# A change to a kernel

A Trainium2 kernel in Tile for eight cores. Each change is traced through the code before it is run; then its result is given, and at the end why.

## The inputs

From the reference program:

~~~python
D_MODEL = 1024
BATCH = 1
SEQ = 1024
DEPTH = 1
HEAD_DIM = 64
MIX_WIDTH = D_MODEL
ATTN_WIDTH = MIX_WIDTH // 2
FOURIER_WIDTH = MIX_WIDTH - ATTN_WIDTH
N_FOURIER_GROUPS = FOURIER_WIDTH // HEAD_DIM
N_Q_HEADS = ATTN_WIDTH // HEAD_DIM
Q_PER_KV = 4
N_KV_HEADS = N_Q_HEADS // Q_PER_KV
KV_WIDTH = N_KV_HEADS * HEAD_DIM
IN_PROJ_WIDTH = FOURIER_WIDTH + ATTN_WIDTH + 2 * KV_WIDTH
WINDOW = 128
BLOCK = 128
N_BUCKETS = 32
MAX_DISTANCE = 128
N_EXPERTS = 16
CAPACITY_FACTOR = 2
D_EXPERT = 1024
N_ADA = 6
EPS = 1e-6
kernel_name = "hybrid_fourier_window_gqa_ec_moe_block"
_drawn_inputs = setup_float32
def setup_float32(seed: int = 0) -> dict:
    key = jax.random.key(0)
    ks = jax.random.split(key, 18)
    f32 = jnp.float32
    nrm = lambda k, shape, s: jax.random.normal(k, shape, f32) * s
    L, D = DEPTH, D_MODEL
    return {
        "x": nrm(ks[0], (BATCH, SEQ, D), 1.0),
        "c": nrm(ks[1], (BATCH, D), 1.0),
        "rel_bias": nrm(ks[2], (N_BUCKETS, N_Q_HEADS), 0.5),
        "w_ada": nrm(ks[3], (L, D, N_ADA * D), 0.5 * D ** -0.5),
        "b_ada": nrm(ks[4], (L, N_ADA * D), 0.02),
        "norm_mix_g": 1.0 + nrm(ks[5], (L, D), 0.02),
        "norm_ffn_g": 1.0 + nrm(ks[6], (L, D), 0.02),
        "w_in": nrm(ks[7], (L, D, IN_PROJ_WIDTH), D ** -0.5),
        "w_fourier": nrm(ks[8], (L, N_FOURIER_GROUPS, HEAD_DIM, HEAD_DIM), HEAD_DIM ** -0.5),
        "b_fourier": nrm(ks[9], (L, N_FOURIER_GROUPS, HEAD_DIM), 0.02),
        "q_norm_g": 1.0 + nrm(ks[10], (L, HEAD_DIM), 0.02),
        "k_norm_g": 1.0 + nrm(ks[11], (L, HEAD_DIM), 0.02),
        "sink": nrm(ks[12], (L, N_Q_HEADS), 1.0),
        "w_out": nrm(ks[13], (L, MIX_WIDTH, D), MIX_WIDTH ** -0.5),
        "w_router": nrm(ks[14], (L, D, N_EXPERTS), D ** -0.5),
        "w_gate": nrm(ks[15], (L, N_EXPERTS, D, D_EXPERT), D ** -0.5),
        "w_up": nrm(ks[16], (L, N_EXPERTS, D, D_EXPERT), D ** -0.5),
        "w_down": nrm(ks[17], (L, N_EXPERTS, D_EXPERT, D), D_EXPERT ** -0.5),
    }
def setup_float32(seed=0):
    import zlib
    import numpy as np
    out = dict(_drawn_inputs(seed))
    spreads = {}
    factors = {'rel_bias': 4.848,
     'b_ada': 3.583,
     'norm_mix_g': 8.0,
     'norm_ffn_g': 8.0,
     'b_fourier': 8.0,
     'q_norm_g': 8.0,
     'k_norm_g': 8.0,
     'sink': 8.0}
    for name, (base, spread) in spreads.items():
        noise = np.random.default_rng([zlib.crc32(name.encode()), seed]).standard_normal(out[name].shape)
        drawn = base * np.exp(spread * noise) if base else spread * noise
        out[name] = __import__('jax').numpy.asarray(drawn.astype(out[name].dtype))
    for name, factor in factors.items():
        out[name] = (out[name] * factor).astype(out[name].dtype)
    return out
def setup_inputs():
    return {k: jnp.asarray(v).astype(jnp.bfloat16) for k, v in setup_float32(0).items()}
~~~

## The kernel

This version passes the check below. Parts that the changes do not touch are left out, as marked.

~~~python
import numpy as np
from concourse import bass, mybir
A = mybir.AluOpType
AF = mybir.ActivationFunctionType
AX = mybir.AxisListType
BF = mybir.dt.bfloat16
F16 = mybir.dt.float16
F32 = mybir.dt.float32
ALL8 = ("core_a", "core_b", "hbm")
NEG = -1e30
EPS = 1e-6
SYNC = mybir.DependencyInfo(mybir.DependencyClass.Sync, mybir.DependencyReason.DATA)
I32 = mybir.dt.int32
GROUP = [list(range(8))]
def input_shard_spec():
    return {
        "w_ada": (None, None, ALL8),
        "b_ada": (None, ALL8),
        "w_gate": (None, ALL8, None, None),
        "w_up": (None, ALL8, None, None),
        "w_down": (None, ALL8, None, None),
    }
# ... lines 23 to 51 left out
def kernel(tc, ins, outs):
# ... lines 53 to 59 left out
    scr = nc.dram_tensor("bias_rows", [8, 512], BF)
    V, S, G, T, Y = nc.vector, nc.scalar, nc.gpsimd, nc.tensor, nc.sync
    def after(later, earlier):
        tc.add_manual_dep(later.ins, earlier.ins.name, SYNC, reason="keep the DMA engines free for an exchange")
        return later
    order = tc.manual_schedule(engines={mybir.EngineType.PE, mybir.EngineType.SP, mybir.EngineType.DVE, mybir.EngineType.Activation, mybir.EngineType.Pool})
    with tc.sbuf_pool(name="keep", bufs=1) as keep, tc.psum_pool(name="ps", bufs=4) as pp, \
            tc.psum_pool(name="pt", bufs=2) as ptt, tc.psum_pool(name="ph", bufs=2) as phh, order:
        def bank(dt=F32):
            return pp.tile([128, 512 if dt == F32 else 1024], dt, name="ps")
        def tbank(dt=F32):
            return ptt.tile([128, 512 if dt == F32 else 1024], dt, name="pt")
        def hbank(dt=F32):
            return phh.tile([128, 512 if dt == F32 else 1024], dt, name="ph")
        wg = [keep.tile([128, 8, 1024], BF, name=f"wg{e}") for e in range(2)]
        wu = [keep.tile([128, 8, 1024], BF, name="wu0"), None]
        xn_all = [keep.tile([128, 8, 256], F16, name=f"xn_all{c}") for c in range(4)]
        x1 = keep.tile([128, 1024], F32, name="x1")
        g2b = keep.tile([128, 1024], F32, name="g2b")
        aff_r = keep.tile([128, 8, 3], F32, name="aff_r")
        mod_all = keep.tile([128, 8, 6], F32, name="mod_all")
        u_all = keep.tile([128, 8, 512], F16, name="u_all")
        G2 = keep.tile([128, 8], F32, name="G2")
        mod16 = keep.tile([128, 48], F16, name="mod16")
        id16 = keep.tile([128, 128], F16, name="id16")
        idbf = keep.tile([128, 128], BF, name="idbf")
        id32 = keep.tile([128, 128], F32, name="id32")
        flip = keep.tile([128, 128], BF, name="flip")
        iota = keep.tile([128, 128], F16, name="iota")
        pidx = keep.tile([128, 1], F32, name="pidx")
        eps = keep.tile([128, 1], F32, name="eps")
        ones16 = keep.tile([128, 8], F16, name="ones16")
        half16 = keep.tile([128, 1], F16, name="half16")
        code = keep.tile([128, 8, 2], I32, name="code")
        mod = mod_all[:].rearrange("p r j -> p (r j)")
        def diag_like(t, pattern_step, base, op, cm):
            V.memset(t[:], 1.0)
            G.affine_select(out=t[:], in_=t[:], compare_op=op, fill=0.0, base=base,
                            pattern=[[pattern_step, 128]], channel_multiplier=cm)
        one_cm = tc.sbuf_pool(name="one", bufs=1)
        rot_cm = tc.sbuf_pool(name="rot", bufs=3)
        with tc.collective(replica_groups=GROUP, shared_outs=[mod_all[:], u_all[:], aff_r[:]] + [t[:] for t in xn_all], sems=7) as cc, \
                one_cm as one, rot_cm as rot:
            c8 = one.tile([128, 8], BF, name="c8")
            S.dma_start(out=c8[:], in_=ins["c"][0].rearrange("(p k) -> p k", p=128))
            wada = one.tile([128, 8, 768], BF, name="wada")
# ... lines 106 to 110 left out
            bada = one.tile([1, 768], BF, name="bada")
            S.dma_start(out=bada[:], in_=ins["b_ada"][:, :])
            rb = one.tile([33, 8], BF, name="rb")
            V.memset(rb[32:33], NEG)
            S.dma_start(out=rb[0:32], in_=ins["rel_bias"][:, :])
            oh = one.tile([33, 512], F16, name="oh")
            S.dma_start(out=oh[:], in_=oh_d[:, :])
            xt = one.tile([128, 3, 1024], BF, name="xt")
# ... lines 119 to 122 left out
            small = one.tile([32, 128], BF, name="small")
            V.memset(small[:], 0.0)
            brow = one.tile([8, 512], BF, name="brow")
# ... lines 126 to 140 left out
            def rsqrt(dst, src, scale):
                S.activation(out=dst, in_=src, func=AF.Ln, scale=scale, bias=eps[:])
                S.activation(out=dst, in_=dst, func=AF.Exp, scale=-0.5)
            ce = one.tile([128, 8], F32, name="ce")
# ... lines 145 to 148 left out
            ca = one.tile([128, 8], F16, name="ca")
# ... lines 150 to 154 left out
            mps = hbank()
            def modulate(ks):
                for k in ks:
                    for j in range(6):
                        T.matmul(mps[:, j:j + 1], lhsT=wada[:, k, j * 128:j * 128 + 128], rhs=ca[:, k:k + 1],
                                 start=(k == 0 and j == 0), stop=False, skip_group_check=True)
            modulate(range(4))
            xss = one.tile([128, 3], F32, name="xss")
            xrs = one.tile([128, 3], F32, name="xrs")
            dg = one.tile([128, 3, 128], F16, name="dg")
            xnT = one.tile([128, 8, 384], F16, name="xnT")
            hT = one.tile([128, 8, 384], F16, name="hT")
            def norm(t):
                junk = rot.tile([128, 1024], BF, name="junk")
                if t:
                    S.activation(out=junk[:], in_=xt[:, t], func=AF.Square, accum_out=xss[:, t:t + 1])
                else:
                    V.scalar_tensor_tensor(out=junk[:], in0=xt[:, t], scalar=1.0, in1=xt[:, t], op0=A.mult, op1=A.mult, accum_out=xss[:, t:t + 1])
            def factor(t):
                rsqrt(xrs[:, t:t + 1], xss[:, t:t + 1], 1.0 / 1024)
                V.tensor_scalar(out=dg[:, t], in0=id16[:], scalar1=xrs[:, t:t + 1], scalar2=None, op0=A.mult)
            def turn_x(t):
                for half in range(2):
                    tps = bank()
                    for i in range(4):
                        d = half * 4 + i
                        T.matmul(tps[:, i * 128:(i + 1) * 128], lhsT=xt[:, t, d * 128:(d + 1) * 128], rhs=dg[:, t], start=True, stop=True)
                    dst = xnT[:, half * 4:half * 4 + 4, t * 128:(t + 1) * 128]
                    if half == 0:
                        V.tensor_copy(dst, tps[:].rearrange("p (a b) -> p a b", a=4))
                    else:
                        S.copy(dst, tps[:].rearrange("p (a b) -> p a b", a=4))
# ... lines 187 to 197 left out
            mod_me = one.tile([128, 6], F32, name="mod_me")
# ... lines 199 to 202 left out
            win = one.tile([128, 8, 1280], BF, name="win")
            w_in = ins["w_in"][0].rearrange("(k p) e -> p k e", p=128)
            dc = one.tile([128, 256], F16, name="dc")
            Y.dma_start(out=dc[:], in_=dc_d[:, :])
            wf = one.tile([128, 4, 128], BF, name="wf")
            V.memset(wf[:], 0.0)
# ... lines 209 to 214 left out
            bias = one.tile([128, 8, 384], BF, name="bias")
            Y.dma_start(out=bias[:], in_=bass.AP(scr[:, :].tensor, 0, [[1, 128], [512, 8], [1, 384]]))
            sink = one.tile([128, 8], BF, name="sink")
            Y.dma_start(out=sink[:], in_=ins["sink"][0].partition_broadcast(128))
            edge = one.tile([128, 2], F32, name="edge")
            Y.dma_start(out=edge[:], in_=edge_d[bass.ds(pid, 1), :].to_broadcast([128, 2]))
            Y.dma_start(out=win[:, :, 0:512], in_=w_in[:, :, 0:512])
            wr = one.tile([128, 8, 16], BF, name="wr")
            Y.dma_start(out=wr[:], in_=ins["w_router"][0].rearrange("(k p) e -> p k e", p=128))
            cs = one.tile([128, 8, 256], F16, name="cs")
# ... lines 225 to 227 left out
            vec = one.tile([128, 32], F32, name="vec")
            V.tensor_copy(vec[:], sps[:, 0:32])
            qk_g = one.tile([128, 1], F32, name="qk_g")
            V.scalar_tensor_tensor(out=qk_g[:], in0=vec[:, 20:21], scalar=0.125, in1=vec[:, 21:22], op0=A.mult, op1=A.mult)
            ab = one.tile([128, 4, 256], F16, name="ab")
# ... lines 233 to 238 left out
            G1 = one.tile([128, 8], F32, name="G1")
# ... lines 240 to 247 left out
            v_sb = one.tile([128, 3, 128], F16, name="v_sb")
            kT = one.tile([128, 384], F16, name="kT")
            kss = one.tile([128, 14], F32, name="kss")
            kn = one.tile([128, 3, 128], F16, name="kn")
# ... lines 252 to 257 left out
            sqk = one.tile([128, 3, 128], F32, name="sqk")
            sqq = one.tile([128, 512], F32, name="sqq")
            u_me = one.tile([128, 512], F16, name="u_me")
# ... lines 261 to 270 left out
            for d in range(8):
                T.matmul(qps[:], lhsT=hT[:, d, 128:256], rhs=win[:, d, 512:1024], start=(d == 0), stop=(d == 7))
            ktp = tbank(F16)
            for t in range(3):
                T.transpose(ktp[:, t * 128:(t + 1) * 128], kn[:, t], id16[:])
            S.copy(kT[:], ktp[:, 0:384])
# ... lines 277 to 281 left out
            qpair = one.tile([128, 4, 2, 64], F16, name="qpair")
# ... lines 283 to 285 left out
            for b, n in ((0, 2), (1, 1)):
                S.copy(v_sb[:, 2 * b:2 * b + n], ksrc[b][:, 0:n, 128:256])
            inc = cc.remote_dma_broadcast_einops(u_all[:], u_me[:], remote_sem=cc.sems[1], repeat="R p c -> S p R c")
            cc.wait_inc(cc.sems[1], inc, acquire=[u_all[:]])
            wout = one.tile([128, 8, 1024], BF, name="wout")
# ... lines 291 to 296 left out
            qT = one.tile([128, 4, 128], F16, name="qT")
# ... lines 298 to 301 left out
            mx = one.tile([128, 8], F32, name="mx")
            nm = one.tile([128, 8], F32, name="nm")
            den = one.tile([128, 8], F32, name="den")
            yps = hbank()
            prs, lpss = {}, {}
            yT = one.tile([128, 8, 128], F16, name="yT")
            cu = one.tile([128, 4, 256], F16, name="cu")
            gates = {}
            def spread(h):
                lpss[h] = bank()
                T.matmul(lpss[h][:, 0:384], lhsT=flip[:], rhs=bias[:, h], start=True, stop=False)
            def logits(h):
                kv, i = h // 4, h % 4
                lo = slice(64 * kv, 64 * kv + 64)
                lps = lpss.pop(h)
                T.matmul(lps[:, 0:384], lhsT=qT[lo, i], rhs=kT[lo, :], start=False, stop=True)
                gates[h] = V.tensor_reduce(out=mx[:, h:h + 1], in_=lps[:, 0:384], op=A.max, axis=AX.X)
                V.tensor_scalar(out=nm[:, h:h + 1], in0=mx[:, h:h + 1], scalar1=sink[:, h:h + 1], scalar2=-1.0, op0=A.max, op1=A.mult)
                prs[h] = rot.tile([128, 384], F16, name="pr", bufs=5)
                S.activation(out=prs[h][:], in_=lps[:, 0:384], func=AF.Exp, bias=nm[:, h:h + 1], accum_out=den[:, h:h + 1])
            def weigh(h):
                kv = h // 4
                lo = slice(64 * kv, 64 * kv + 64)
                ptp = tbank(F16)
                for t in range(3):
                    T.transpose(ptp[:, t * 128:(t + 1) * 128], prs[h][:, t * 128:(t + 1) * 128], id16[:])
                pT = rot.tile([128, 384], F16, name="pT", bufs=4)
                if h % 2:
                    S.copy(pT[:], ptp[:, 0:384])
                else:
                    V.tensor_copy(pT[:], ptp[:, 0:384])
                return pT, lo
            def mix(h, pT, lo):
                for t in range(3):
                    T.matmul(yps[:, h * 64:(h + 1) * 64], lhsT=pT[:, t * 128:(t + 1) * 128], rhs=v_sb[:, t, lo], start=(t == 0), stop=(t == 2))
            dbanks = {}
            def fourier(ct):
                if ct % 2 == 0:
                    dbanks[ct // 2] = hbank()
                dps = dbanks[ct // 2][:, (ct % 2) * 256:(ct % 2) * 256 + 256]
                for r in range(8):
                    T.matmul(dps, lhsT=u_all[:, r, ct * 128:(ct + 1) * 128], rhs=cs[:, r], start=(r == 0), stop=(r == 7))
                if ct % 2:
                    S.copy(cu[:, ct - 1:ct + 1], dbanks[ct // 2][:].rearrange("p (a b) -> p a b", a=2))
            held = {}
            for h in range(2):
                spread(h)
            for h in range(13):
# ... lines 350 to 353 left out
                if 0 <= h - 3 < 8:
# ... lines 355 to 359 left out
            g1b = one.tile([128, 1024], F32, name="g1b")
            def across(dst, base, copy):
                for half in range(2):
                    gps = bank()
                    for i in range(4):
                        col = base + half * 4 + i
                        T.matmul(gps[:, i * 128:(i + 1) * 128], lhsT=mod16[:, col:col + 1].to_broadcast([128, 128]), rhs=id16[:], start=True, stop=True)
                    copy(dst[:, half * 512:(half + 1) * 512], gps[:])
            across(g1b, 16, S.copy)
            wrs = one.tile([128, 8, 16], F16, name="wrs")
            V.tensor_tensor(out=wrs[:], in0=wr[:], in1=G2[:].unsqueeze(2).to_broadcast([128, 8, 16]), op=A.mult)
            bps2 = tbank()
            for d in range(8):
                T.matmul(bps2[:, 0:16], lhsT=mod16[:, 24 + d:25 + d].to_broadcast([128, 128]), rhs=wr[:, d], start=(d == 0), stop=(d == 7))
            rbase = one.tile([128, 16], F32, name="rbase")
            V.tensor_copy(rbase[:], bps2[:, 0:16])
            sk = one.tile([128, 8], F32, name="sk")
            V.tensor_tensor(out=sk[:], in0=sink[:], in1=nm[:], op=A.add)
            S.activation(out=sk[:], in_=sk[:], func=AF.Exp)
            V.tensor_tensor(out=den[:], in0=den[:], in1=sk[:], op=A.add)
            V.reciprocal(den[:], den[:])
            ya = one.tile([128, 512], F16, name="ya")
# ... lines 382 to 389 left out
            ytp = tbank(F16)
            for i in range(4):
                T.transpose(ytp[:, i * 128:(i + 1) * 128], ya[:, i * 128:(i + 1) * 128], id16[:])
            S.copy(yT[:, 4:8], ytp[:, 0:512].rearrange("p (i q) -> p i q", i=4))
            xss2 = one.tile([128, 4], F32, name="xss2")
            x1h = one.tile([128, 1024], F16, name="x1h")
            xtp = tbank(F16)
            xn2T = one.tile([128, 1024], F16, name="xn2T")
            rps = hbank()
            def send(c):
                inc = cc.remote_dma_broadcast_einops(xn_all[c][:], x1h[:, c * 256:(c + 1) * 256], remote_sem=cc.sems[3 + c], repeat="R p c -> S p R c")
                cc.wait_inc(cc.sems[3 + c], inc, acquire=[xn_all[c][:]])
            def turn(c):
                for d in (2 * c, 2 * c + 1):
                    T.transpose(xtp[:, d * 128:(d + 1) * 128], x1h[:, d * 128:(d + 1) * 128], id16[:])
                if c % 2:
                    sl = slice((c - 1) * 256, (c + 1) * 256)
                    V.tensor_copy(xn2T[:, sl], xtp[:, sl])
            for c in range(4):
                sl = slice(c * 256, c * 256 + 256)
                ops = bank()
                for ct in (0, 1, 2, 3, 4, 5, 6, 7):
                    T.matmul(ops[:, 0:256], lhsT=yT[:, ct], rhs=wout[:, ct, sl], start=(ct == 0), stop=(ct == 7))
# ... lines 413 to 415 left out
                junk = rot.tile([128, 1024], BF, name="junk")
# ... lines 417 to 424 left out
            ss2 = one.tile([128, 1], F32, name="ss2")
            eps2 = one.tile([128, 1], F32, name="eps2")
# ... lines 427 to 430 left out
            rmx = one.tile([128, 1], F32, name="rmx")
            rsum = one.tile([128, 1], F32, name="rsum")
            lg = one.tile([128, 16], F32, name="lg")
            aff = one.tile([128, 16], F32, name="aff")
            pay = one.tile([128, 8, 3], F32, name="pay")
# ... lines 436 to 440 left out
            V.reciprocal(rsum[:], rsum[:])
# ... lines 442 to 446 left out
        with tc.sbuf_pool(name="two", bufs=1, reuse_waits="tile") as two, tc.sbuf_pool(name="rot2", bufs=3, reuse_waits="tile") as rot2:
            masks = [two.tile([128, 1024], F16, name=f"mask{i}") for i in range(8)]
            key = two.tile([128, 8, 2], F32, name="key")
            key1 = two.tile([128, 8, 2], F32, name="key1")
# ... lines 451 to 453 left out
            rinv = two.tile([128, 8], F32, name="rinv")
            wt = two.tile([128, 8, 2], F16, name="wt")
            V.reciprocal(rinv[:], aff_r[:, :, 2])
            V.tensor_tensor(out=wt[:], in0=aff_r[:, :, 0:2], in1=rinv[:].unsqueeze(2).to_broadcast([128, 8, 2]), op=A.mult)
            arow = [two.tile([128, 1024], F32, name=f"arow{e}") for e in range(2)]
            aps = []
            for e in range(2):
                for half in range(2):
                    aps.append(bank())
                    for i in range(4):
                        R = half * 4 + i
                        T.transpose(aps[-1][:, i * 128:(i + 1) * 128], key1[:, R, e:e + 1].to_broadcast([128, 128]), id32[:])
            def fill(e):
                V.tensor_copy(arow[e][:, 0:512], aps[2 * e][:])
                S.copy(arow[e][:, 512:1024], aps[2 * e + 1][:])
            wd = [two.tile([128, 8, 1024], BF, name=f"wd{e}") for e in range(2)]
            wu[1] = two.tile([128, 8, 1024], BF, name="wu1")
# ... lines 471 to 474 left out
            widths = (256, 256, 256, 128, 128)
            cols = [slice(sum(widths[:c]), sum(widths[:c + 1])) for c in range(5)]
# ... lines 477 to 481 left out
            first = True
            def count(lhs, col, weight):
                nonlocal first
                T.matmul(rkp[:, col:col + 1], lhsT=lhs, rhs=weight, start=first, stop=False, skip_group_check=True)
                first = False
            warm = tbank()
            def keep_warm():
                T.matmul(warm[:], lhsT=idbf[:], rhs=idbf[:].unsqueeze(1).to_broadcast([128, 4, 128]), start=True, stop=True)
# ... lines 490 to 496 left out
            for e, R in tiles:
# ... lines 498 to 505 left out
                    (V if w == "V" else G).tensor_scalar(out=m[:], in0=arow[e][:], scalar1=key[:, R, e:e + 1], scalar2=None, op0=A.is_lt)
                for J in range(8):
                    count(m[:, J * 128:(J + 1) * 128], e * 8 + J, half16[:] if w == "S" else ones16[:, 0:1])
                keep_warm()
            rank = two.tile([128, 2, 8], F32, name="rank")
            for e in range(2):
                V.tensor_scalar(out=rank[:, e], in0=rkp[:, e * 8:e * 8 + 8], scalar1=64.0 * split[e].count("S"), scalar2=None, op0=A.add)
            pick = two.tile([128, 8, 2, 128], F16, name="pick")
# ... lines 514 to 516 left out
            xT = two.tile([128, 8, 256], F16, name="xT")
            gbank = [bank() for _ in range(4)]
            def gather(J, d):
                T.matmul(gbank[d // 2][:, (d % 2) * 256:(d % 2) * 256 + 256], lhsT=xn_all[d // 2][:, J, (d % 2) * 128:(d % 2) * 128 + 128],
                         rhs=pick[:, J].rearrange("p e s -> p (e s)"), start=(J == 0 and d % 2 == 0), stop=(J == 7), skip_group_check=True)
# ... lines 522 to 534 left out
            wps = hbank()
# ... lines 536 to 538 left out
            wsl = two.tile([128, 2], F32, name="wsl")
            V.tensor_copy(wsl[:], wps[:, 0:2])
            act = [two.tile([128, 8, 128], BF, name=f"act{e}") for e in range(2)]
            def project(w, e, half):
                ps = bank()
                for i in range(4):
                    f = half * 4 + i
                    for d in range(8):
                        T.matmul(ps[:, i * 128:(i + 1) * 128], lhsT=w[e][:, d, f * 128:(f + 1) * 128], rhs=xT[:, d, e * 128:(e + 1) * 128], start=(d == 0), stop=(d == 7))
                return ps
            pT = [two.tile([128, 1024], BF, name=f"pickT{e}") for e in range(2)]
            for e in range(2):
                sgs = []
                for half in range(2):
                    gp = project(wg, e, half)
                    sg = rot2.tile([128, 512], F32, name="sg")
                    S.activation(out=sg[:], in_=gp[:], func=AF.Silu)
                    sgs.append(sg)
                for half in range(2):
                    rps2 = tbank()
                    for i in range(4):
                        J = half * 4 + i
                        T.transpose(rps2[:, i * 128:(i + 1) * 128], rank[:, e, J:J + 1].to_broadcast([128, 128]), id32[:])
                    sl = slice(half * 512, half * 512 + 512)
                    V.tensor_scalar(out=pT[e][:, sl], in0=rps2[:], scalar1=pidx[:], scalar2=None, op0=A.is_equal)
# ... lines 564 to 566 left out
            across(g2b, 40, S.copy)
            n_c = len(cols)
            recv_t = keep.tile([128, 8192], BF, name="wg0")
            out_t = keep.tile([128, 8192], BF, name="wu0")
            recvs = [recv_t[:, 8 * sl.start:8 * sl.stop].rearrange("p (r c) -> p r c", r=8) for sl in cols]
            out_all = [out_t[:, 8 * sl.start:8 * sl.stop].rearrange("p (r c) -> p r c", r=8) for sl in cols]
            with tc.collective(replica_groups=GROUP, shared_outs=recvs + out_all, sems=2 * n_c) as cc:
                def down(c):
                    sl, w = cols[c], widths[c]
                    yp = bank()
                    ysb = rot2.tile([128, 2, 256], BF, name="ysb")
                    for e in range(2):
                        for f in range(8):
                            T.matmul(yp[:, e * w:(e + 1) * w], lhsT=act[e][:, f], rhs=wd[e][:, f, sl], start=(f == 0), stop=(f == 7))
                    S.activation(out=ysb[:, 0, 0:w], in_=yp[:, 0:w], func=AF.Copy, scale=wsl[:, 0:1])
                    V.tensor_scalar(out=ysb[:, 1, 0:w], in0=yp[:, w:2 * w], scalar1=wsl[:, 1:2], scalar2=None, op0=A.mult)
                    part = two.tile([128, 8, w], BF, name=f"part{c}")
                    per = 512 // w
                    for jj in range(8 // per):
                        pps = bank() if jj % 2 else tbank()
                        for k in range(per):
                            J = jj * per + k
                            for e in range(2):
                                T.matmul(pps[:, k * w:(k + 1) * w], lhsT=pT[e][:, J * 128:(J + 1) * 128], rhs=ysb[:, e, 0:w], start=(e == 0), stop=(e == 1))
                        dst = part[:, per * jj:per * jj + per].rearrange("p a b -> p (a b)")
                        if jj % 4 == 1:
                            V.tensor_copy(dst, pps[:])
                        else:
                            S.copy(dst, pps[:])
                    inc = cc.remote_dma_broadcast_einops(recvs[c], part[:], remote_sem=cc.sems[c], rearrange="R p S c -> S p R c")
                    cc.wait_inc(cc.sems[c], inc, acquire=[recvs[c]])
                def finish(c, on_pe):
                    sl, w = cols[c], widths[c]
                    tmp = rot2.tile([128, 256], F32, name="tmp")
                    fin = rot2.tile([128, 256], BF, name="fin")
                    if on_pe:
                        fps = hbank()
                        for R in range(8):
                            T.matmul(fps[:, 0:w], lhsT=idbf[:], rhs=recvs[c][:, R], start=(R == 0), stop=(R == 7))
                        total = fps[:, 0:w]
                    else:
                        half = rot2.tile([128, 4, 256], F32, name="half", bufs=1)
                        V.tensor_tensor(out=half[:, :, 0:w], in0=recvs[c][:, 0:4], in1=recvs[c][:, 4:8], op=A.add)
                        V.tensor_tensor(out=half[:, 0:2, 0:w], in0=half[:, 0:2, 0:w], in1=half[:, 2:4, 0:w], op=A.add)
                        V.tensor_tensor(out=half[:, 0, 0:w], in0=half[:, 0, 0:w], in1=half[:, 1, 0:w], op=A.add)
                        total = half[:, 0, 0:w]
                    V.tensor_tensor(out=tmp[:, 0:w], in0=total, in1=g2b[:, sl], op=A.mult)
                    V.tensor_tensor(out=fin[:, 0:w], in0=tmp[:, 0:w], in1=x1[:, sl], op=A.add)
                    inc = cc.remote_dma_broadcast_einops(out_all[c], fin[:, 0:w], remote_sem=cc.sems[n_c + c], repeat="R p c -> S p R c")
                    cc.wait_inc(cc.sems[n_c + c], inc, acquire=[out_all[c]])
                    Y.dma_start(out=out[0].rearrange("(r p) c -> p r c", p=128)[:, :, sl], in_=out_all[c])
                down(0)
                down(1)
                finish(0, False)
                down(2)
                finish(1, False)
                down(3)
                finish(2, False)
                down(4)
                finish(3, True)
                finish(4, True)
~~~

## The check

Each version is built for the chip and then run in the instruction-level simulator with its race detector on. The run must end, and the outputs must be finite and agree with the reference within bounds. A version can fail by a data race, a semaphore race, a deadlock, NaN or inf, wrong values, a read of memory that it has not written, or a refusal by the build. The simulator fills memory that was never written with NaN and refuses most reads of bytes that still belong to an earlier tile. Tile gives a tile its slot at its first write; tiles of one tag take their slots in the order in which the code first writes them, while other ready work may be reordered; a deadlock over slots is found when the kernel is built. The race detector takes semaphore waits and drains, with what follows from them, as order. Queue order serves between TensorE's matmuls and transposes, except in the row-tile case below; on another engine it does not order a compute instruction's write after an earlier compute instruction's read, whatever the distance. It also counts as data races, when nothing orders them, two engines on one PSUM bank and 32-partition quadrant, reads included; two matmuls from different row tiles of one tiling mode into one bank and quadrant; and two Pool instructions in which different Q7 cores both read or both write the same 16 partitions, the cores being counted from each operand's start partition. A wait on an engine's compute instruction covers its earlier compute instructions. Most reads of SBUF or PSUM bytes last written under another tensor's name are refused, padding included.

## Change 1, to the kernel above

~~~diff
--- before.py
+++ after.py
@@ -138,6 +138,10 @@
             G.dma_start(out=small[16:20], in_=ins["b_fourier"][0].rearrange("(k g) d -> k (g d)", g=2))
             for row, name in ((20, "q_norm_g"), (21, "k_norm_g")):
                 G.dma_start(out=small[row:row + 1].rearrange("o (h c) -> o h c", h=2), in_=ins[name][:, :].unsqueeze(1).to_broadcast([1, 2, 64]))
+            wf = one.tile([128, 4, 128], BF, name="wf")
+            V.memset(wf[:], 0.0)
+            def keep_warm(where, n=512):
+                T.matmul(where[:, 0:n], lhsT=idbf[:], rhs=idbf[:].unsqueeze(1).to_broadcast([128, 4, 128])[:, 0:n // 128], start=True, stop=True)
             def rsqrt(dst, src, scale):
                 S.activation(out=dst, in_=src, func=AF.Ln, scale=scale, bias=eps[:])
                 S.activation(out=dst, in_=dst, func=AF.Exp, scale=-0.5)
@@ -204,16 +208,14 @@
             w_in = ins["w_in"][0].rearrange("(k p) e -> p k e", p=128)
             dc = one.tile([128, 256], F16, name="dc")
             Y.dma_start(out=dc[:], in_=dc_d[:, :])
-            wf = one.tile([128, 4, 128], BF, name="wf")
-            V.memset(wf[:], 0.0)
             for h in range(2):
                 Y.dma_start(out=wf[64 * h:64 * h + 64, :, 64 * h:64 * h + 64],
                             in_=ins["w_fourier"][0].rearrange("(k g) c d -> g c k d", g=2)[h])
             Y.dma_start(out=win[:, :, 1024:1280], in_=w_in[:, :, 1024:1280])
             Y.dma_start(out=win[:, 0:4, 512:1024], in_=w_in[:, 0:4, 512:1024])
             after(Y.dma_start(out=win[:, 4:8, 512:1024], in_=w_in[:, 4:8, 512:1024]), gate1)
-            bias = one.tile([128, 8, 384], BF, name="bias")
-            Y.dma_start(out=bias[:], in_=bass.AP(scr[:, :].tensor, 0, [[1, 128], [512, 8], [1, 384]]))
+            bias = one.tile([128, 8, 386], BF, name="bias")
+            Y.dma_start(out=bias[:, :, 0:384], in_=bass.AP(scr[:, :].tensor, 0, [[1, 128], [512, 8], [1, 384]]))
             sink = one.tile([128, 8], BF, name="sink")
             Y.dma_start(out=sink[:], in_=ins["sink"][0].partition_broadcast(128))
             edge = one.tile([128, 2], F32, name="edge")
@@ -236,6 +238,9 @@
                     T.matmul(fps[:, c * 256:c * 256 + 128], lhsT=dc[:, 0:128], rhs=wf[:, ct + c], start=True, stop=True)
                     T.matmul(fps[:, c * 256 + 128:c * 256 + 256], lhsT=dc[:, 128:256], rhs=wf[:, ct + c], start=True, stop=True)
                 V.tensor_copy(ab[:, ct:ct + 2].rearrange("p a b -> p (a b)"), fps[:])
+            wps0 = tbank()
+            for _ in range(6):
+                keep_warm(wps0)
             G1 = one.tile([128, 8], F32, name="G1")
             V.scalar_tensor_tensor(out=G1[:], in0=mod[:, 8:16], scalar=1.0, in1=vec[:, 0:8], op0=A.add, op1=A.mult)
             for d in range(8):
@@ -246,7 +251,7 @@
             V.scalar_tensor_tensor(out=G2[:], in0=mod[:, 32:40], scalar=1.0, in1=vec[:, 8:16], op0=A.add, op1=A.mult)
             V.tensor_copy(mod16[:], mod)
             v_sb = one.tile([128, 3, 128], F16, name="v_sb")
-            kT = one.tile([128, 384], F16, name="kT")
+            kT = one.tile([128, 386], F16, name="kT")
             kss = one.tile([128, 14], F32, name="kss")
             kn = one.tile([128, 3, 128], F16, name="kn")
             kbank = [bank(), bank()]
@@ -268,12 +273,16 @@
                                 in1=kss[:, 4 * b:4 * b + 2 * n].rearrange("p (t h) -> p t h", t=n).unsqueeze(3).to_broadcast([128, n, 2, 64]), op=A.mult)
             V.tensor_scalar(out=bias[:, :, 0:128], in0=bias[:, :, 0:128], scalar1=edge[:, 0:1], scalar2=None, op0=A.add)
             V.tensor_scalar(out=bias[:, :, 256:384], in0=bias[:, :, 256:384], scalar1=edge[:, 1:2], scalar2=None, op0=A.add)
+            V.tensor_copy(bias[:, :, 384], sink[:])
+            V.memset(kT[:, 384:386], 0.0)
             for d in range(8):
                 T.matmul(qps[:], lhsT=hT[:, d, 128:256], rhs=win[:, d, 512:1024], start=(d == 0), stop=(d == 7))
+            for b, n in ((0, 2), (1, 1)):
+                S.copy(v_sb[:, 2 * b:2 * b + n], ksrc[b][:, 0:n, 128:256])
             ktp = tbank(F16)
             for t in range(3):
                 T.transpose(ktp[:, t * 128:(t + 1) * 128], kn[:, t], id16[:])
-            S.copy(kT[:], ktp[:, 0:384])
+            S.copy(kT[:, 0:384], ktp[:, 0:384])
             S.square(sqq[:], qps[:])
             V.tensor_reduce(out=kss[:, 6:14], in_=sqq[:].rearrange("p (h c) -> p h c", h=8), op=A.add, axis=AX.X)
             rsqrt(kss[:, 6:14], kss[:, 6:14], 1.0 / 64)
@@ -283,8 +292,6 @@
             V.tensor_tensor(out=qpair[:].rearrange("p i k c -> p k i c"), in0=qps[:].rearrange("p (k i c) -> p k i c", k=2, i=4),
                             in1=kss[:, 6:14].rearrange("p (k i) -> p k i", k=2).unsqueeze(3).to_broadcast([128, 2, 4, 64]), op=A.mult)
             gate2 = S.copy(u_me[:], ups[:])
-            for b, n in ((0, 2), (1, 1)):
-                S.copy(v_sb[:, 2 * b:2 * b + n], ksrc[b][:, 0:n, 128:256])
             inc = cc.remote_dma_broadcast_einops(u_all[:], u_me[:], remote_sem=cc.sems[1], repeat="R p c -> S p R c")
             cc.wait_inc(cc.sems[1], inc, acquire=[u_all[:]])
             wout = one.tile([128, 8, 1024], BF, name="wout")
@@ -299,26 +306,23 @@
             for i in range(4):
                 T.transpose(qtp[:, i * 128:(i + 1) * 128], qpair[:, i].rearrange("p k c -> p (k c)"), id16[:])
             V.tensor_scalar(out=qT[:], in0=qtp[:, 0:512].rearrange("p (i q) -> p i q", i=4), scalar1=qk_g[:], scalar2=None, op0=A.mult)
-            mx = one.tile([128, 8], F32, name="mx")
             nm = one.tile([128, 8], F32, name="nm")
             den = one.tile([128, 8], F32, name="den")
             yps = hbank()
             prs, lpss = {}, {}
             yT = one.tile([128, 8, 128], F16, name="yT")
             cu = one.tile([128, 4, 256], F16, name="cu")
-            gates = {}
             def spread(h):
                 lpss[h] = bank()
-                T.matmul(lpss[h][:, 0:384], lhsT=flip[:], rhs=bias[:, h], start=True, stop=False)
+                T.matmul(lpss[h][:, 0:386], lhsT=flip[:], rhs=bias[:, h], start=True, stop=False)
             def logits(h):
                 kv, i = h // 4, h % 4
                 lo = slice(64 * kv, 64 * kv + 64)
                 lps = lpss.pop(h)
-                T.matmul(lps[:, 0:384], lhsT=qT[lo, i], rhs=kT[lo, :], start=False, stop=True)
-                gates[h] = V.tensor_reduce(out=mx[:, h:h + 1], in_=lps[:, 0:384], op=A.max, axis=AX.X)
-                V.tensor_scalar(out=nm[:, h:h + 1], in0=mx[:, h:h + 1], scalar1=sink[:, h:h + 1], scalar2=-1.0, op0=A.max, op1=A.mult)
-                prs[h] = rot.tile([128, 384], F16, name="pr", bufs=5)
-                S.activation(out=prs[h][:], in_=lps[:, 0:384], func=AF.Exp, bias=nm[:, h:h + 1], accum_out=den[:, h:h + 1])
+                T.matmul(lps[:, 0:386], lhsT=qT[lo, i], rhs=kT[lo, :], start=False, stop=True)
+                V.tensor_reduce(out=nm[:, h:h + 1], in_=lps[:, 0:385], op=A.max, axis=AX.X, negate=True)
+                prs[h] = rot.tile([128, 386], F16, name="pr", bufs=5)
+                S.activation(out=prs[h][:, 0:385], in_=lps[:, 0:385], func=AF.Exp, bias=nm[:, h:h + 1], accum_out=den[:, h:h + 1])
             def weigh(h):
                 kv = h // 4
                 lo = slice(64 * kv, 64 * kv + 64)
@@ -343,6 +347,14 @@
                     T.matmul(dps, lhsT=u_all[:, r, ct * 128:(ct + 1) * 128], rhs=cs[:, r], start=(r == 0), stop=(r == 7))
                 if ct % 2:
                     S.copy(cu[:, ct - 1:ct + 1], dbanks[ct // 2][:].rearrange("p (a b) -> p a b", a=2))
+            g1b = one.tile([128, 1024], F32, name="g1b")
+            rbase = one.tile([128, 16], F32, name="rbase")
+            wrs = one.tile([128, 8, 16], F16, name="wrs")
+            def across(dst, base, half, where, copy):
+                for i in range(4):
+                    col = base + half * 4 + i
+                    T.matmul(where[:, i * 128:(i + 1) * 128], lhsT=mod16[:, col:col + 1].to_broadcast([128, 128]), rhs=id16[:], start=True, stop=True)
+                copy(dst[:, half * 512:(half + 1) * 512], where[:])
             held = {}
             for h in range(2):
                 spread(h)
@@ -351,32 +363,19 @@
                     logits(h)
                 if h + 2 < 8:
                     spread(h + 2)
+                if h in (1, 3):
+                    across(g1b, 16, h // 2, hbank(), S.copy)
+                if h == 5:
+                    bps2 = hbank()
+                    for d in range(8):
+                        T.matmul(bps2[:, 0:16], lhsT=mod16[:, 24 + d:25 + d].to_broadcast([128, 128]), rhs=wr[:, d], start=(d == 0), stop=(d == 7))
+                    V.tensor_copy(rbase[:], bps2[:, 0:16])
                 if 0 <= h - 3 < 8:
                     held[h - 3] = weigh(h - 3)
                 if 0 <= h - 5 < 8:
                     mix(h - 5, *held[h - 5])
                 if h in (6, 7, 8, 9):
                     fourier(h - 6)
-            g1b = one.tile([128, 1024], F32, name="g1b")
-            def across(dst, base, copy):
-                for half in range(2):
-                    gps = bank()
-                    for i in range(4):
-                        col = base + half * 4 + i
-                        T.matmul(gps[:, i * 128:(i + 1) * 128], lhsT=mod16[:, col:col + 1].to_broadcast([128, 128]), rhs=id16[:], start=True, stop=True)
-                    copy(dst[:, half * 512:(half + 1) * 512], gps[:])
-            across(g1b, 16, S.copy)
-            wrs = one.tile([128, 8, 16], F16, name="wrs")
-            V.tensor_tensor(out=wrs[:], in0=wr[:], in1=G2[:].unsqueeze(2).to_broadcast([128, 8, 16]), op=A.mult)
-            bps2 = tbank()
-            for d in range(8):
-                T.matmul(bps2[:, 0:16], lhsT=mod16[:, 24 + d:25 + d].to_broadcast([128, 128]), rhs=wr[:, d], start=(d == 0), stop=(d == 7))
-            rbase = one.tile([128, 16], F32, name="rbase")
-            V.tensor_copy(rbase[:], bps2[:, 0:16])
-            sk = one.tile([128, 8], F32, name="sk")
-            V.tensor_tensor(out=sk[:], in0=sink[:], in1=nm[:], op=A.add)
-            S.activation(out=sk[:], in_=sk[:], func=AF.Exp)
-            V.tensor_tensor(out=den[:], in0=den[:], in1=sk[:], op=A.add)
             V.reciprocal(den[:], den[:])
             ya = one.tile([128, 512], F16, name="ya")
             V.tensor_tensor(out=ya[:].rearrange("p (h c) -> p h c", h=8), in0=yps[:].rearrange("p (h c) -> p h c", h=8),
@@ -387,10 +386,7 @@
                 T.matmul(yfp, lhsT=ab[:, ct, 0:128], rhs=cu[:, ct, 0:128], start=True, stop=False)
                 T.matmul(yfp, lhsT=ab[:, ct, 128:256], rhs=cu[:, ct, 128:256], start=False, stop=True)
             V.tensor_tensor(out=yT[:, 0:4], in0=fps[:].rearrange("p (a b) -> p a b", a=4), in1=vec[:, 16:20].unsqueeze(2).to_broadcast([128, 4, 128]), op=A.add)
-            ytp = tbank(F16)
-            for i in range(4):
-                T.transpose(ytp[:, i * 128:(i + 1) * 128], ya[:, i * 128:(i + 1) * 128], id16[:])
-            S.copy(yT[:, 4:8], ytp[:, 0:512].rearrange("p (i q) -> p i q", i=4))
+            V.tensor_tensor(out=wrs[:], in0=wr[:], in1=G2[:].unsqueeze(2).to_broadcast([128, 8, 16]), op=A.mult)
             xss2 = one.tile([128, 4], F32, name="xss2")
             x1h = one.tile([128, 1024], F16, name="x1h")
             xtp = tbank(F16)
@@ -405,11 +401,19 @@
                 if c % 2:
                     sl = slice((c - 1) * 256, (c + 1) * 256)
                     V.tensor_copy(xn2T[:, sl], xtp[:, sl])
+            opss = [bank() for _ in range(4)]
+            for c in range(4):
+                for ct in range(4):
+                    T.matmul(opss[c][:, 0:256], lhsT=yT[:, ct], rhs=wout[:, ct, c * 256:c * 256 + 256], start=(ct == 0), stop=False)
+            ytp = tbank(F16)
+            for i in range(4):
+                T.transpose(ytp[:, i * 128:(i + 1) * 128], ya[:, i * 128:(i + 1) * 128], id16[:])
+            S.copy(yT[:, 4:8], ytp[:, 0:512].rearrange("p (i q) -> p i q", i=4))
             for c in range(4):
                 sl = slice(c * 256, c * 256 + 256)
-                ops = bank()
-                for ct in (0, 1, 2, 3, 4, 5, 6, 7):
-                    T.matmul(ops[:, 0:256], lhsT=yT[:, ct], rhs=wout[:, ct, sl], start=(ct == 0), stop=(ct == 7))
+                ops = opss[c]
+                for ct in (4, 5, 6, 7):
+                    T.matmul(ops[:, 0:256], lhsT=yT[:, ct], rhs=wout[:, ct, sl], start=False, stop=(ct == 7))
                 V.tensor_tensor(out=x1[:, sl], in0=ops[:, 0:256], in1=g1b[:, sl], op=A.mult)
                 V.tensor_tensor(out=x1[:, sl], in0=x1[:, sl], in1=xt[:, 1, sl], op=A.add)
                 S.activation(out=x1h[:, sl], in_=x1[:, sl], func=AF.Copy, scale=xrs[:, 1:2])
@@ -422,6 +426,7 @@
             turn(3)
             for d in range(8):
                 T.matmul(rps[:, 0:16], lhsT=xn2T[:, d * 128:(d + 1) * 128], rhs=wrs[:, d], start=(d == 0), stop=(d == 7))
+            g2ps = [bank(), bank()]
             ss2 = one.tile([128, 1], F32, name="ss2")
             eps2 = one.tile([128, 1], F32, name="eps2")
             V.scalar_tensor_tensor(out=eps2[:], in0=xrs[:, 1:2], scalar=EPS, in1=xrs[:, 1:2], op0=A.mult, op1=A.mult)
@@ -438,6 +443,8 @@
             V.tensor_reduce(out=rmx[:], in_=lg[:], op=A.max, axis=AX.X)
             V.tensor_scalar(out=rmx[:], in0=rmx[:], scalar1=-1.0, scalar2=None, op0=A.mult)
             S.activation(out=aff[:], in_=lg[:], func=AF.Exp, bias=rmx[:], accum_out=rsum[:])
+            for half in range(2):
+                across(g2b, 40, half, g2ps[half], S.copy)
             V.reciprocal(rsum[:], rsum[:])
             V.tensor_scalar(out=pay[:, :, 0:2], in0=aff[:].rearrange("p (s e) -> p s e", s=8), scalar1=rsum[:], scalar2=2.0 ** -27, op0=A.mult, op1=A.max)
             inc = cc.remote_dma_broadcast_einops(aff_r[:], pay[:], remote_sem=cc.sems[2], rearrange="R p S e -> S p R e")
@@ -472,8 +479,8 @@
                 src = ins[name][0, e].rearrange("(k p) f -> p k f", p=128)
                 for q in range(4):
                     after(Y.dma_start(out=w[e][:, 2 * q:2 * q + 2], in_=src[:, 2 * q:2 * q + 2]), gate3)
-            widths = (256, 256, 256, 128, 128)
-            cols = [slice(sum(widths[:c]), sum(widths[:c + 1])) for c in range(5)]
+            widths = (256, 256, 256, 256)
+            cols = [slice(sum(widths[:c]), sum(widths[:c + 1])) for c in range(4)]
             for sl in cols:
                 for e in range(2):
                     src = ins["w_down"][0, e].rearrange("(k p) f -> p k f", p=128)
@@ -485,8 +492,6 @@
                 T.matmul(rkp[:, col:col + 1], lhsT=lhs, rhs=weight, start=first, stop=False, skip_group_check=True)
                 first = False
             warm = tbank()
-            def keep_warm():
-                T.matmul(warm[:], lhsT=idbf[:], rhs=idbf[:].unsqueeze(1).to_broadcast([128, 4, 128]), start=True, stop=True)
             split = (["V", "S", "V", "S", "V", "V", "S", "V"], ["V", "S", "V", "P", "V", "S", "V", "S"])
             tiles = [(e, R) for e in range(2) for R in range(8)]
             turns = {"V": 0, "S": 0, "P": 0}
@@ -494,7 +499,7 @@
             depth = {"V": 3, "S": 3, "P": 2}
             made = []
             fill(0)
-            for e, R in tiles:
+            for n, (e, R) in enumerate(tiles):
                 if (e, R) == (0, 2):
                     fill(1)
                 w = split[e][R]
@@ -506,7 +511,8 @@
                     (V if w == "V" else G).tensor_scalar(out=m[:], in0=arow[e][:], scalar1=key[:, R, e:e + 1], scalar2=None, op0=A.is_lt)
                 for J in range(8):
                     count(m[:, J * 128:(J + 1) * 128], e * 8 + J, half16[:] if w == "S" else ones16[:, 0:1])
-                keep_warm()
+                if n >= 8:
+                    keep_warm(warm)
             rank = two.tile([128, 2, 8], F32, name="rank")
             for e in range(2):
                 V.tensor_scalar(out=rank[:, e], in0=rkp[:, e * 8:e * 8 + 8], scalar1=64.0 * split[e].count("S"), scalar2=None, op0=A.add)
@@ -532,6 +538,11 @@
                         S.activation(out=xT[:, d], in_=src, func=AF.Identity, scale=G2[:, d:d + 1], bias=mod[:, 24 + d:25 + d])
                     else:
                         V.tensor_scalar(out=xT[:, d], in0=src, scalar1=G2[:, d:d + 1], scalar2=mod[:, 24 + d:25 + d], op0=A.mult, op1=A.add)
+            ptp = []
+            for e in range(2):
+                ptp.append(tbank(F16))
+                for J in range(8):
+                    T.transpose(ptp[e][:, J * 128:(J + 1) * 128], pick[:, J, e], id16[:])
             wps = hbank()
             for e in range(2):
                 for J in range(8):
@@ -554,32 +565,28 @@
                     sg = rot2.tile([128, 512], F32, name="sg")
                     S.activation(out=sg[:], in_=gp[:], func=AF.Silu)
                     sgs.append(sg)
-                for half in range(2):
-                    rps2 = tbank()
-                    for i in range(4):
-                        J = half * 4 + i
-                        T.transpose(rps2[:, i * 128:(i + 1) * 128], rank[:, e, J:J + 1].to_broadcast([128, 128]), id32[:])
-                    sl = slice(half * 512, half * 512 + 512)
-                    V.tensor_scalar(out=pT[e][:, sl], in0=rps2[:], scalar1=pidx[:], scalar2=None, op0=A.is_equal)
+                V.tensor_single_scalar(out=pT[e][:], in_=ptp[e][:], scalar=0.0, op=A.is_gt)
                 for half in range(2):
                     up = project(wu, e, half)
                     V.tensor_tensor(out=act[e][:, half * 4:half * 4 + 4].rearrange("p a b -> p (a b)"), in0=sgs[half][:], in1=up[:], op=A.mult)
-            across(g2b, 40, S.copy)
             n_c = len(cols)
             recv_t = keep.tile([128, 8192], BF, name="wg0")
             out_t = keep.tile([128, 8192], BF, name="wu0")
             recvs = [recv_t[:, 8 * sl.start:8 * sl.stop].rearrange("p (r c) -> p r c", r=8) for sl in cols]
             out_all = [out_t[:, 8 * sl.start:8 * sl.stop].rearrange("p (r c) -> p r c", r=8) for sl in cols]
             with tc.collective(replica_groups=GROUP, shared_outs=recvs + out_all, sems=2 * n_c) as cc:
+                ysbs = {}
                 def down(c):
                     sl, w = cols[c], widths[c]
-                    yp = bank()
-                    ysb = rot2.tile([128, 2, 256], BF, name="ysb")
+                    yp = hbank()
+                    ysbs[c] = rot2.tile([128, 2, 256], BF, name="ysb", bufs=3)
                     for e in range(2):
                         for f in range(8):
                             T.matmul(yp[:, e * w:(e + 1) * w], lhsT=act[e][:, f], rhs=wd[e][:, f, sl], start=(f == 0), stop=(f == 7))
-                    S.activation(out=ysb[:, 0, 0:w], in_=yp[:, 0:w], func=AF.Copy, scale=wsl[:, 0:1])
-                    V.tensor_scalar(out=ysb[:, 1, 0:w], in0=yp[:, w:2 * w], scalar1=wsl[:, 1:2], scalar2=None, op0=A.mult)
+                    for e in range(2):
+                        S.activation(out=ysbs[c][:, e, 0:w], in_=yp[:, e * w:(e + 1) * w], func=AF.Copy, scale=wsl[:, e:e + 1])
+                def scatter(c):
+                    sl, w = cols[c], widths[c]
                     part = two.tile([128, 8, w], BF, name=f"part{c}")
                     per = 512 // w
                     for jj in range(8 // per):
@@ -587,9 +594,9 @@
                         for k in range(per):
                             J = jj * per + k
                             for e in range(2):
-                                T.matmul(pps[:, k * w:(k + 1) * w], lhsT=pT[e][:, J * 128:(J + 1) * 128], rhs=ysb[:, e, 0:w], start=(e == 0), stop=(e == 1))
+                                T.matmul(pps[:, k * w:(k + 1) * w], lhsT=pT[e][:, J * 128:(J + 1) * 128], rhs=ysbs[c][:, e, 0:w], start=(e == 0), stop=(e == 1))
                         dst = part[:, per * jj:per * jj + per].rearrange("p a b -> p (a b)")
-                        if jj % 4 == 1:
+                        if jj % 4 == 1 or c == n_c - 1 and jj % 2:
                             V.tensor_copy(dst, pps[:])
                         else:
                             S.copy(dst, pps[:])
@@ -617,11 +624,13 @@
                     Y.dma_start(out=out[0].rearrange("(r p) c -> p r c", p=128)[:, :, sl], in_=out_all[c])
                 down(0)
                 down(1)
+                scatter(0)
+                down(2)
+                scatter(1)
                 finish(0, False)
-                down(2)
+                down(3)
+                scatter(2)
                 finish(1, False)
-                down(3)
+                scatter(3)
                 finish(2, False)
-                down(4)
                 finish(3, True)
-                finish(4, True)
~~~

### Trace

1. The hunks, in order.
- `wf` and its memset move earlier; `keep_warm(where, n)` is defined.
- `bias` grows from 384 to 386 columns per head; its DMA now names `bias[:, :, 0:384]`.
- `wps0 = tbank()` takes six warming matmuls.
- `kT` grows to 386 columns.
- `bias[:, :, 384]` receives `sink`; `kT[:, 384:386]` is zeroed; the `v_sb` copies move earlier; the `kT` copy is narrowed to 0:384.
- `spread` and `logits` use 386 columns; the reduce and Exp use 385; `mx`, `gates` and `sk` go; `nm` comes from a negated reduce.
- `across` takes a bank argument; `g1b` and `bps2` move into the head loop on `hbank`.
- `wrs` moves; `ytp` comes after the first half of the output projection, in four `opss` banks.
- `g2ps` takes two banks and `g2b` is filled before the router payload.
- Widths become four of 256; `keep_warm(warm)` runs for `n >= 8`.
- `ptp` holds transposed `pick`; `pT` becomes `is_gt 0`.
- `down` is split into `down` and `scatter`; `ysb` has three buffers; the tail is reordered.

2. `wf` and warming. The memset on V still precedes the `Y.dma_start` into its diagonal blocks, in the tile's own name, so Tile orders the two. `keep_warm(wps0)` writes 512 fp32 columns, which is one bank, and nobody reads it. The later `warm` call uses the same shape. The writer of `idbf` is in left-out lines.

3. `kT`. `V.memset(kT[:, 384:386], 0.0)` covers all 128 partitions, and `S.copy(kT[:, 0:384], ktp[:, 0:384])` covers the rest. All 386 columns read as `kT[lo, :]` are written. The two writes are disjoint, so V and S cannot collide here.

4. `bias`. Is each of its 386 columns written before `spread` reads it?
- The DMA writes 0:384.
- The two `edge` operations rewrite 0:128 and 256:384.
- `V.tensor_copy(bias[:, :, 384], sink[:])` writes an `[128, 8]` view, the single column 384 of each head.
- No printed line writes column 385. The tile is declared inside the diff and all its printed writers are those four.

5. The reader: `T.matmul(lpss[h][:, 0:386], lhsT=flip[:], rhs=bias[:, h], start=True, stop=False)`. For h=0, `bias[:, 0]` is columns 0 to 385 of row 0; element 385 is included on all 128 partitions. For h=3 and h=7 the same holds at offsets 3*386+385 and 7*386+385. A `tile()` call initialises nothing, so the moving operand contains 128 never-written bf16 elements per head.

6. Does a later narrowing excuse it? The reduce reads `lps[:, 0:385]` and Exp reads `lps[:, 0:385]`. Each moving column produces its own output column, so bad data stays in PSUM column 385, which nobody reads. The softmax values would therefore be clean. But the matmul itself has already read unwritten SBUF, and the check names such a read as a failure. The first one is `spread(0)`, on every schedule and on every core.

7. The softmax algebra otherwise. Column 384 adds `sink` through `flip`; the sink is the same on each partition, so reversing partitions leaves it alone, and `kT` adds zero. `nm` is minus the maximum including the sink, and `den` accumulates 385 terms, so removing `sk` is consistent. `prs` has 386 columns, 385 written, and `weigh` reads only up to 384. That access closes.

8. `v_sb` and `across`. The moved copies read `ksrc` under Tile's tracking and write all three tiles of `v_sb` before `mix(0)`. `across(g1b, 16, h // 2, hbank(), S.copy)` runs at h=1 and h=3 with half 0 and 1, so both halves of `g1b` are filled. `yps` is first written at h=5 by `mix(0)`, after the two `across` banks and `bps2`, each of which has a copy to release it; only one of the two `ph` slots is then held by `yps`, leaving one for `dbanks` at h=6 and h=8. No slot cycle appears.

9. `opss`. Four banks fill the `ps` tag; each has ct 0 to 3 with `start` at ct=0, and then 4 to 7 without it. They are separate banks, so one `start` cannot clear another group's bits; the Trainium skill's page on PSUM gives the bank as the cleared extent. `ytp` is written before `xtp` and released by the S copy. The `x1` operations release `opss` before `g2ps` needs slots. `mod16` is written on V well before.

10. `ptp`. Each holds 8 times 128 F16 columns, 2048 bytes, one bank; the two take both `pt` slots after `warm`. No `tbank` is requested until `scatter(0)`, after both `is_gt` reads, so they release. A transposed one-hot exceeds zero only at the picked token, matching the old comparison. The exact values of `pick` are in left-out lines. VectorE may read a 2-byte dtype from PSUM, as the PSUM page of the Trainium skill states, and the output is in SBUF.

11. Tail. Four columns of 256 cover 1024 and need eight semaphores, matching `sems=2 * n_c`. `ysb` slots: c=0,1,2 occupy three; `down(3)` reuses c=0's, read by `scatter(0)`, which is earlier. `yp` on `hbank` is released by two ACT copies. `part` totals 8*1024*2 = 16384 bytes as before. With `per` = 2, jj runs 0 to 3 and covers all eight J. This closes.

12. Weighing. The certain fault is step 5: column 385 of `bias` is read by the first `spread` without a writer. Because the NaN ends in a column nobody consumes, wrong output is not expected; an unwritten-read report is, with a NaN report at the matmul as the alternative wording. No build refusal or deadlock was found ahead of it. The forecast is a read of never-written memory.

Verdict before the run: it reads memory that it has not written, or goes out of bounds (chance of passing: 7 in 100).

### Result

The version read memory that it had not written, or went out of bounds.

~~~text
concourse.bass_interp.WorkerFailure: Worker process crashed during simulation: 1 (exit code 1), 2 (exit code 1), 3 (exit code 1), 4 (exit code 1), 5 (exit code 1), 6 (exit code 1), 7 (exit code 1), 8 (exit code 1)
Worker 1 raised RuntimeError: Attempt to read data for sbuf tensor bias_320 (id: 52) accessed memory that's partially uninitialized
(The other workers' errors are in this exception's `raised`, and on stderr.)
~~~

## Trying a fix

Steps 4 and 5 already found this fault: `bias_320` is the 386-column `bias`, and "partially uninitialized" fits its column 385, read by `spread`. The repair can write that column in every head and keep the even width; zero matches the zeroed `kT[:, 384:386]`.

~~~diff
--- before.py
+++ after.py
@@ -275,4 +275,5 @@
             V.tensor_scalar(out=bias[:, :, 256:384], in0=bias[:, :, 256:384], scalar1=edge[:, 1:2], scalar2=None, op0=A.add)
             V.tensor_copy(bias[:, :, 384], sink[:])
+            V.memset(bias[:, :, 385], 0.0)
             V.memset(kT[:, 384:386], 0.0)
             for d in range(8):
~~~

The DMA fills columns 0 to 383, the copy fills 384 and the memset fills 385, so all 386 columns of all 8 heads are written before `spread(0)`. The memset overlaps no other write and takes no space. PSUM column 385 becomes zero and stays unread. The remaining risk is a second fault in the moved banks or the reordered tail, hidden because the run stopped at the first spread; the slots recounted show none. Chance of passing: 84 in 100.

The patched version passed the check.

The run confirms that one added write is enough for the check; the patched version was not run on a chip. The patch cures the fault by giving column 385 a defined zero in every head, and it gives up no part of the change, at the price of one small memset on V. `prs` also has an unwritten column 385, but `weigh` stops at 384, so no printed line needs mending there.

## Why change 1 failed

The rule comes from the check: a matmul's read of SBUF bytes never written is refused, whatever becomes of the result. Before the change `bias` had 384 columns and its DMA filled all of them, which protected the full-width read `rhs=bias[:, h]`.

A chip would likely give the same outputs (not run). The TensorE page of the Trainium skill has one output column per streamed column, so stray bits reach only PSUM column 385, which no printed line reads. Here only the checker objects.

The trace in hindsight. The forecast before the first run was right, and for the real cause. Steps 4 and 5 decided it, by counting the written columns against those that the matmul takes. Step 6's point that the narrowed reads do not excuse the matmul is settled by the message, which also settles step 12's choice between two wordings: an unwritten read, not NaN. The passing run of the patched version settles the doubts that steps 2 and 10 left to omitted lines, the writer of `idbf` and the values of `pick`, for the simulator alone. No second fault showed.

To carry over. When a tile is widened for an extra column and padded to a rounder width, count the columns its writers cover against the slice each reader takes, padding included: a matmul reads its whole moving operand even where the consumer of its output stops one column short.
